# A change to a kernel

A Trainium2 kernel in raw Bass. Each change is traced through the code before it is run; then its result is given, and at the end why.

## The inputs

From the reference program:

~~~python
D_MODEL = 2048
BATCH = 1
SEQ = 256
DEPTH = 1
CHUNK = 64
N_META = 16
LEFT_PAD = CHUNK - N_META
Q_BLOCK = 128
MLA_HEADS = 16
Q_LORA = 512
KV_LORA = 512
QK_NOPE = 128
QK_ROPE = 64
V_HEAD = 128
MLA_WIDTH = MLA_HEADS * V_HEAD
MLA_SCALE = (QK_NOPE + QK_ROPE) ** -0.5
RET_HEADS = 8
RET_DK = 256
RET_DV = 256
RET_WIDTH = RET_HEADS * RET_DV
ROPE_BASE = 10000.0
IN_SIZES = (Q_LORA, KV_LORA, QK_ROPE, RET_HEADS * RET_DK, RET_HEADS * RET_DK, RET_WIDTH, RET_WIDTH, D_MODEL, D_MODEL)
IN_WIDTH = sum(IN_SIZES)
N_GROUPS = 4
EXPERTS_PER_GROUP = 8
N_EXPERTS = N_GROUPS * EXPERTS_PER_GROUP
TOP_K = 2
D_FF_EXPERT = 512
MOE_BLOCK = 128
ALPHA = (2.0 * DEPTH) ** 0.25
BETA = (8.0 * DEPTH) ** -0.25
LN_EPS = 1e-5
kernel_name = 'hybrid_mla_retention_hmoe_deepnorm'
_drawn_inputs = setup_inputs
def setup_inputs(seed: int = 0) -> dict:
    key = jax.random.key(seed)
    ks = jax.random.split(key, 24)
    f32 = jnp.float32
    def nrm(k, shape, scale):
        return jax.random.normal(k, shape, f32) * scale
    return {
        'x': nrm(ks[0], (BATCH, SEQ, D_MODEL), 1.0),
        'meta': nrm(ks[1], (N_META, D_MODEL), 1.0),
        'ln_in_g': 1.0 + nrm(ks[2], (D_MODEL,), 0.02),
        'ln_in_b': nrm(ks[3], (D_MODEL,), 0.02),
        'w_in': nrm(ks[4], (DEPTH, D_MODEL, IN_WIDTH), D_MODEL ** -0.5),
        'w_uq': nrm(ks[5], (DEPTH, Q_LORA, MLA_HEADS * (QK_NOPE + QK_ROPE)), Q_LORA ** -0.5),
        'w_ukv': nrm(ks[6], (DEPTH, KV_LORA, MLA_HEADS * (QK_NOPE + V_HEAD)), KV_LORA ** -0.5),
        'cq_g': 1.0 + nrm(ks[7], (DEPTH, Q_LORA), 0.02),
        'ckv_g': 1.0 + nrm(ks[8], (DEPTH, KV_LORA), 0.02),
        'ret_gn_g': 1.0 + nrm(ks[9], (DEPTH, RET_WIDTH), 0.02),
        'w_pa': nrm(ks[10], (DEPTH, MLA_WIDTH, D_MODEL), BETA * MLA_WIDTH ** -0.5),
        'w_pb': nrm(ks[11], (DEPTH, RET_WIDTH, D_MODEL), BETA * RET_WIDTH ** -0.5),
        'w_out': nrm(ks[12], (DEPTH, D_MODEL, D_MODEL), BETA * D_MODEL ** -0.5),
        'ln1_g': 1.0 + nrm(ks[13], (DEPTH, D_MODEL), 0.02),
        'ln1_b': nrm(ks[14], (DEPTH, D_MODEL), 0.02),
        'w_group': nrm(ks[15], (DEPTH, D_MODEL, N_GROUPS), D_MODEL ** -0.5),
        'b_group': nrm(ks[16], (DEPTH, N_GROUPS), 0.01),
        'w_expert': nrm(ks[17], (DEPTH, D_MODEL, N_EXPERTS), D_MODEL ** -0.5),
        'b_expert': nrm(ks[18], (DEPTH, N_EXPERTS), 0.01),
        'w1': nrm(ks[19], (DEPTH, N_EXPERTS, D_MODEL, D_FF_EXPERT), D_MODEL ** -0.5),
        'w3': nrm(ks[20], (DEPTH, N_EXPERTS, D_MODEL, D_FF_EXPERT), D_MODEL ** -0.5),
        'w2': nrm(ks[21], (DEPTH, N_EXPERTS, D_FF_EXPERT, D_MODEL), BETA * D_FF_EXPERT ** -0.5),
        'ln2_g': 1.0 + nrm(ks[22], (DEPTH, D_MODEL), 0.02),
        'ln2_b': nrm(ks[23], (DEPTH, D_MODEL), 0.02),
    }
def setup_inputs(seed=0):
    import zlib
    import numpy as np
    out = dict(_drawn_inputs(seed))
    spreads = {}
    factors = {'w_uq': 2.671,
     'cq_g': 8.0,
     'ckv_g': 8.0,
     'ret_gn_g': 32.166,
     'b_expert': 16.603,
     'ln2_g': 22.495,
     'ln2_b': 22.981,
     'b_group': 40.806}
    for name, (base, spread) in spreads.items():
        noise = np.random.default_rng([zlib.crc32(name.encode()), seed]).standard_normal(out[name].shape)
        drawn = base * np.exp(spread * noise) if base else spread * noise
        out[name] = __import__('jax').numpy.asarray(drawn.astype(out[name].dtype))
    for name, factor in factors.items():
        out[name] = (out[name] * factor).astype(out[name].dtype)
    return out
~~~

## The kernel

This version passes the check below. Parts that the changes do not touch are left out, as marked.

~~~python
from contextlib import ExitStack
import concourse.bass as bass
from concourse import mybir
F32 = mybir.dt.float32
F32R = mybir.dt.float32r
I32 = mybir.dt.int32
U32 = mybir.dt.uint32
ALU = mybir.AluOpType
ACT = mybir.ActivationFunctionType
AXX = mybir.AxisListType.X
P = 128
D_MODEL = 2048
KD = D_MODEL // P
N_META = 16
SEQ = 256
TT = SEQ // P
LT = N_META + SEQ
X0, X1 = N_META, N_META + P
EPS = 1e-5
ALPHA = 2.0 ** 0.25
H_MLA, NOPE, ROPE, VH = 16, 128, 64, 128
RANK = 512
KR = RANK // P
MLA_SCALE = (NOPE + ROPE) ** -0.5
# ... lines 25 to 28 left out
LAT_BANK, SS_BANK, LAT_C0 = (0, 4), (6, 5), (N_META, 0)
# ... lines 30 to 45 left out
N_KV = N_KR + 1
# ... lines 47 to 58 left out
        self.eng, self.sem, self.count, self.shift = eng, sem, 0, 0
    def after(self, ins):
        ins.then_inc(self.sem, 1)
        self.count += 1
        self.eng.wait_ge(self.sem, self.count + self.shift)
# ... lines 64 to 68 left out
def moe_trunk(nc, ins, out):
    ctx = ExitStack()
    base = (nc.sbuf_base + 63) // 64 * 64
    end = nc.sbuf_usable_end
    def place(name, shape, at, dtype=F32):
        size = 4
        for s in shape[1:]:
            size *= s
        assert base + at + size <= end, (name, base + at + size, end)
        return nc.alloc_sbuf_tensor_at(name, shape, dtype, offset=base + at)
    def sem(name):
        return ctx.enter_context(nc.semaphore(name))
    with ctx:
# ... lines 82 to 87 left out
        otl = place("otl", [P, KD, SEQ], 149504, F32R)
        xin = place("xin", [P, TT, D_MODEL], 133120)
        xme = place("xme", [N_META, D_MODEL], 149504)
        mrg = place("mrg", [P, TT, D_MODEL], 165888)
        cqh = place("cqh", [P, KR, LT], 165888, F32R)
        cql = place("cql", [P, KR, LT], 170240, F32R)
        ckh = place("ckh", [P, KR, LT], 174592, F32R)
        ckl = place("ckl", [P, KR, LT], 178944, F32R)
        ht_tmp = place("ht_tmp", [P, 4, LT], 32768)
        clat = place("clat", [P, 2, KR, LT], 133120)
        csq = place("csq", [P, 2, KR, LT], 141824)
        crs = place("crs", [P, 2, LT], 150528)
        krt = place("krt", [P, LT], 152704)
        krt2 = place("krt2", [P, LT], 153792)
        A0 = 32768
        KT0, KT1 = X0 + P, X1 + P
        kn = place("kn", [P, H_MLA, LT], A0)
        vm = place("vm", [P, H_MLA * VH], A0 + 17408)
        prob = place("prob", [P, 2, KT0 + KT1], A0 + 25600)
        pt = place("pt", [P, 2, 3 * P], A0 + 28928)
# ... lines 108 to 113 stand in the diff
        vx = place("vx", [P, TT, H_MLA * VH], 183296)
        ptm = place("ptm", [P, 2, SEQ], 199680)
        cos_a = place("cos_a", [P, LT], 201728)
        sin_a = place("sin_a", [P, LT], 202816)
        gate = place("gate", [P, TT, 512], 183296)
        gtmp = place("gtmp", [P, TT, 512], 187392)
        decay = place("decay", [P, H_RET, 2 * P], A0)
        decay_m = place("decay_m", [N_META, H_RET, SEQ], A0 + 8192)
        rk = place("rk", [P, 2, 2, LT], A0 + 16384)
        rq = place("rq", [P, 2, 2, SEQ], A0 + 20736)
        vt = place("vt", [P, 4, LT], A0 + 24832)
        rope_t = place("rope_t", [P, 2, 2, LT], A0 + 24832)
        R0 = 183296
        vn = place("vn", [P, TT, 2 * DK], R0)
        vnm = place("vnm", [P, 2 * DK], R0 + 4096)
        st = place("st", [P, 2, 3 * P], R0 + 6144)
        stm = place("stm", [P, 2, SEQ], R0 + 9216)
        sil = place("sil", [P, TT, 512], R0 + 11264)
        onat = place("onat", [P, 2, TT, DK], R0 + 15360)
        obt = place("obt", [P, 2, SEQ], R0 + 19456)
        K0 = 204800
        ident = place("ident", [P, P], K0)
        rot = place("rot", [P, P], K0 + 512)
        ones = place("ones", [P, P], K0 + 1024)
        cos_b = place("cos_b", [P, LT], K0 + 1536)
        sin_b = place("sin_b", [P, LT], K0 + 2624)
        kr = place("kr", [P, 2, LT], K0 + 3712)
        lngb = place("lngb", [P, 2, KD], K0 + 6336)
        lng, lnb = lngb[:, 0, :], lngb[:, 1, :]
        cg = place("cg", [P, 2, KR], K0 + 6464)
        gng = place("gng", [P, KD], K0 + 6496)
        bst = place("bst", [P, 3, 4, 6], K0 + 6560)
        mv = place("mv", [P, 3, 2], K0 + 6848)
        var = place("var", [P, 4], K0 + 6880)
        rstd = place("rstd", [P, 4], K0 + 6912)
        half = place("half", [P, 4], K0 + 6944)
        gst = place("gst", [P, TT, 6], K0 + 6976)
        gmv = place("gmv", [P, 2, TT, 2], K0 + 7040)
# ... lines 152 to 157 stand in the diff
        rs0 = place("rs0", [P, TT], K0 + 7840)
        xr = place("xr", [P, TT, D_MODEL], 98304)
        gr = place("gr", [P, 2, D_MODEL], 114688)
        ps = ctx.enter_context(nc.psum_tensor("ps", [P, 8, 512], F32))
        s_ident = sem("s_ident")
        s_const = sem("s_const")
        s_late = sem("s_late")
        s_first = sem("s_first")
        s_wh0 = sem("s_wh0")
        s_wl0 = sem("s_wl0")
        s_x = [sem(f"s_x{t}") for t in range(TT + 1)]
        s_zero = sem("s_zero")
        s_raw = [sem(f"s_raw{i}") for i in range(RING1)]
        s_wh = sem("s_wh")
        s_wl = sem("s_wl")
        s_wused = sem("s_wused")
        s_half = sem("s_half")
        s_var = sem("s_var")
        s_rstd = sem("s_rstd")
        s_xn = sem("s_xn")
        s_nmr = sem("s_nmr")
        s_xa = sem("s_xa")
        s_tab = sem("s_tab")
        s_tr = sem("s_tr")
        s_hv = sem("s_hv")
        s_hh = sem("s_hh")
        s_hl = sem("s_hl")
        s_lat = sem("s_lat")
        s_ss = sem("s_ss")
        s_sv = sem("s_sv")
        s_sq = sem("s_sq")
# ... lines 189 to 194 stand in the diff
        s_gt0 = sem("s_gt0")
        s_gc0 = sem("s_gc0")
        s_gst = sem("s_gst")
        s_rd = sem("s_rd")
        s_rx = [sem(f"s_rx{j}") for j in range(4)]
        s_dve = sem("s_dve")
        s_qc = sem("s_qc")
        s_kc = sem("s_kc")
        s_vc = sem("s_vc")
        s_rotd = sem("s_rotd")
        s_qr = sem("s_qr")
        s_sc = sem("s_sc")
        s_mx = sem("s_mx")
        s_ex = sem("s_ex")
        s_pn = sem("s_pn")
        s_pt = sem("s_pt")
        s_ptc = sem("s_ptc")
        s_pv = sem("s_pv")
        s_oa = sem("s_oa")
        s_g = sem("s_g")
# ... lines 215 to 231 left out
        def rows(w, u, c0, width=512):
            return w[512 * u:512 * (u + 1), bass.ds(c0, width)].rearrange("(k p) n -> p k n", p=P)
# ... lines 234 to 291 left out
        before = place("before", [P, P], K0 + 3072)
# ... lines 293 to 369 left out
        FIRST_BANK = (7, 6, 5, 4, 3, 2, 7, 6)
        G_FIRST = (8, 9, 10, 11, 16, 18, 20, 22)
        LAST_BANK = (0, 1, 6, 7)
        def sync_experts(sp):
            def load(turn, x, src):
# ... lines 375 to 380 left out
                else:
                    if n == RING2:
                        sp.wait_ge(s_h1, TT)
                        sp.wait_ge(s_lg, 1)
                        sp.dma_start(ln2g[:, :], ins["ln2_g"].broadcast_to([P, D_MODEL])).then_inc(s_ln2, 16)
# ... lines 386 to 423 left out
            sp.dma_start(ln2b[:, :], ins["ln2_b"].broadcast_to([P, D_MODEL])).then_inc(s_ln2b, 16)
# ... lines 425 to 430 left out
        def stage_constants(pool):
            pool.wait_ge(s_m, 9)
            for dst, src in ((ln1g[:, :], ins["ln1_g"].broadcast_to([P, D_MODEL])),
                             (ln1b[:, :], ins["ln1_b"].broadcast_to([P, D_MODEL])),
                             (wr[:, :, 0:N_GROUPS], ins["w_group"][0].rearrange("(k p) n -> p k n", p=P)),
                             (wr[:, :, N_GROUPS:], ins["w_expert"][0].rearrange("(k p) n -> p k n", p=P)),
                             (brt[:, 0:N_GROUPS], ins["b_group"].broadcast_to([P, N_GROUPS])),
                             (brt[:, N_GROUPS:], ins["b_expert"].broadcast_to([P, N_EXP])),
# ... lines 439 to 465 left out
        def scalar_experts(act):
# ... lines 467 to 475 left out
            def gathered(g, par, q, bank=None):
                act.wait_ge(s_gt, 8 * g + q + 1)
                nc.scalar.activation(xg[:, par, 2 * q:2 * q + 2, :, :],
                                     ps[:, bank or 7 - q % 2, :].rearrange("p (k a c) -> p k a c", k=2, a=2),
# ... lines 480 to 568 left out
        def vector_experts(dve, own):
# ... lines 570 to 596 left out
            def b3(v, n):
                return v.unsqueeze(2).broadcast_to([P, TT, n])
            def first_max(values, n, oh, tmp, top):
                own.after(nc.vector.tensor_reduce(top, values, AXX, ALU.max))
                own.after(nc.vector.tensor_tensor(tmp, values, b3(top, n), ALU.is_ge))
                own.after(nc.vector.scalar_tensor_tensor(tmp, tmp, -64.0, order[:, 0:n].unsqueeze(1).broadcast_to([P, TT, n]),
# ... lines 603 to 616 left out
            own.after(nc.vector.tensor_tensor(r1[:, :, 0:G], gl, brt[:, 0:G].unsqueeze(1).broadcast_to([P, TT, G]), ALU.add))
            first_max(r1[:, :, 0:G], G, ohg[:, :, :], r2[:, :, 0:G], rs[:, 0:2])
            own.after(nc.vector.tensor_scalar(gmask[:, :, :], ohg[:, :, :], -1.0, 1e30, ALU.add, ALU.mult))
            own.after(nc.vector.tensor_tensor(r1[:, :, :], el, brt[:, G:G + E].unsqueeze(1).broadcast_to([P, TT, E]), ALU.add))
            r14 = r1[:, :, :].rearrange("p t (g e) -> p t g e", g=G)
            own.after(nc.vector.tensor_tensor(r14, r14, gmask[:, :, :].unsqueeze(3).broadcast_to([P, TT, G, PER_GROUP]), ALU.add))
# ... lines 623 to 633 left out
            def gather_matrix(g, col):
                need(dve, s_gt, 8 * g)
                slots = slots2[:, :].rearrange("p (a s) -> p a s", a=2).unsqueeze(1).broadcast_to([P, TT, 2, SLOTS])
                ranks = rk_[:, :, bass.ds(col, 2)].unsqueeze(3).broadcast_to([P, TT, 2, SLOTS])
# ... lines 638 to 645 left out
            def combine_weights():
# ... lines 647 to 649 left out
                for k, oh in enumerate((oh1, oh2)):
# ... lines 651 to 671 left out
                own.after(nc.vector.tensor_tensor(wt[:, :, :], oh1[:, :, :], ex[:, :, 0:1].broadcast_to([P, TT, E]), ALU.mult))
                own.after(nc.vector.tensor_tensor(r2[:, :, :], oh2[:, :, :], ex[:, :, 1:2].broadcast_to([P, TT, E]), ALU.mult))
                own.after(nc.vector.tensor_tensor(wd[:, :, :, 0], wt[:, :, :], r2[:, :, :], ALU.add))
                dve.wait_ge(s_tok, 1)
                own.after(nc.vector.scalar_tensor_tensor(wd[:, :, :, 1], oh2[:, :, :], float(SEQ),
                                                         tokm[:, :].unsqueeze(2).broadcast_to([P, TT, E]),
                                                         ALU.mult, ALU.add))
                own.after(nc.vector.memset(beyond[:, :], float(OUTSIDE)))
            def select(turn, p):
                need(dve, s_hm, 2 * turn)
                slots = slots2[:, :].unsqueeze(1).unsqueeze(1).broadcast_to([P, TT, 2, 2 * SLOTS])
                ranks = rk_[:, :, bass.ds(2 * p, 2)].unsqueeze(3).broadcast_to([P, TT, 2, 2 * SLOTS])
# ... lines 684 to 802 left out
        def tensor_experts(pe, turn_stream, logits):
            for j in range(4):
                turn_stream(j)
            def keep_warm(count):
                for _ in range(count):
                    nc.tensor.matmul(ps[:, 4, 0:P], ones[:, :], ident[:, :], start=True, stop=True, skip_group_check=True)
# ... lines 809 to 815 left out
            def gather(g, q, *waits):
# ... lines 817 to 820 left out
                bank = ps[:, 7 - q % 2, :].rearrange("p (k a h s) -> p k a h s", k=2, a=2, h=2)
                for b in range(2):
                    for h, src in enumerate((xh1, xl1)):
                        for t in range(TT):
                            m = nc.tensor.matmul(bank[:, b, :, h, :], src[:, t, 2 * q + b, :],
                                                 pg[:, t, :].rearrange("p (a s) -> p a s", a=2),
                                                 start=t == 0, stop=t == 1, skip_group_check=True)
                m.then_inc(s_gt, 1)
            def first_gather(q, h):
                bank = ps[:, FIRST_BANK[q], :].rearrange("p (k a h s) -> p k a h s", k=2, a=2, h=2)
                for b in range(2):
                    for t in range(TT):
                        m = nc.tensor.matmul(bank[:, b, :, h, :], (xh1, xl1)[h][:, t, 2 * q + b, :],
                                             pg[:, t, :].rearrange("p (a s) -> p a s", a=2),
                                             start=t == 0, stop=t == 1, skip_group_check=True)
                if h:
                    m.then_inc(s_gt, 1)
            def unit(turn, x, pairs_, start, stop):
# ... lines 839 to 844 left out
                for i, (o, s, c) in enumerate(pairs_):
                    st, sp_ = (start and (i == 0 or not one)), (stop and (i == 3 or not one))
                    if raw:
                        m = nc.tensor.matmul(o, s.bitcast(F32), raw2[:, slot2(x), c:c + 512], start=st, stop=sp_,
                                             skip_group_check=True)
                    else:
                        nc.tensor.matmul(o, s, wh2[:, x % HELD, c:c + 512], start=st, stop=False, skip_group_check=True)
                        m = nc.tensor.matmul(o, s, wl2[:, slot2(x), c:c + 512], start=False, stop=sp_,
                                             skip_group_check=True)
# ... lines 854 to 859 left out
            def mix(turn, j, a, *waits):
# ... lines 861 to 865 left out
                for v in range(2):
                    for f in range(KF):
                        c = SLOTS * (4 * v + f)
                        nc.tensor.matmul(ps[:, 6, c:c + SLOTS], ab[:, v, P * f:P * (f + 1)], fold[:, :],
                                         start=True, stop=True, skip_group_check=True)
                for t in range(TT):
                    m = nc.tensor.matmul(ps[:, 7, 0:2], pd[:, t, a, :], wdc[:, t, a, :], start=t == 0, stop=t == 1,
                                         skip_group_check=True)
                m.then_inc(s_hm, 1)
            def pair(turn, par, first=False, early=False, last=False):
                for x in body(first):
# ... lines 877 to 892 left out
                    if early and k == 8:
                        pe.wait_ge(s_mxr, 1)
                        nc.tensor.transpose(ps[0:1, 5, 0:P], rs[:, 18:19], ident[:, :]).then_inc(s_mxt, 1)
# ... lines 896 to 968 left out
        def _(sp):
# ... lines 970 to 972 left out
            def job(n, turn, w, c0):
                for u in range(4):
                    load(n + u, turn, unit_view(raw1, (n + u) % RING1), rows(w, u, c0))
# ... lines 976 to 984 left out
            sp.dma_start(gscr.rearrange("a (k p) -> (a k) p", p=P), grow[:, :]).then_inc(s_gst, 16)
# ... lines 986 to 993 left out
            for g in range(MLA_PAIRS):
# ... lines 995 to 998 left out
                head = NOPE + ROPE
                for to, at, width in ((0, 0, head), (head + ROPE, head, NOPE), (head, head + NOPE, ROPE)):
# ... lines 1001 to 1008 left out
            with sp.Fori(1, RET_PAIRS + 1) as i:
                for j, c in enumerate((C_RK, C_RQ, C_RV, C_RG)):
# ... lines 1011 to 1015 left out
            sp.wait_ge(s_gst, 16)
            for j in range(4):
                c = slice(512 * j, 512 * (j + 1))
                sp.dma_start(xr[:, :, c], ins["x"][0, :, c].rearrange("(t p) n -> p t n", p=P)).then_inc(s_rx[j], 16)
                for v in range(2):
                    sp.dma_start(gr[:, v, c], gscr[v:v + 1, c].broadcast_to([P, 512])).then_inc(s_rx[j], 16)
# ... lines 1022 to 1024 left out
        def _(act):
# ... lines 1026 to 1046 left out
            def latent_hi(j, count):
                act.wait_ge(s_cn, KR * count)
                c = LAT_C0[j]
                nc.scalar.activation((cqh, ckh)[j][:, :, c:LT], csq[:, j, :, c:LT], ACT.Copy).then_inc(s_ch, 1)
            def key_copy(g):
                act.wait_ge(s_wused, N_KV + g + 1)
                b = 4 * (g % 2)
                nc.scalar.activation(kn[:, 2 * g:2 * g + 2, :], ps[:, b:b + 2, 0:LT], ACT.Copy).then_inc(s_kc, 1)
            def query_copy(g):
                act.wait_ge(s_wused, N_Q + g + 1)
                b = 2 * (g % 4)
                nc.scalar.activation(qro[:, 2 * g + 1, :], ps[:, b + 1, 0:SEQ], ACT.Copy).then_inc(s_qc, 1)
                nc.scalar.activation(qn[:, 2 * g:2 * g + 2, :], ps[:, b, :].rearrange("p (a q) -> p a q", a=2),
                                     ACT.Copy).then_inc(s_qc, 1)
            def softmax(h):
                act.wait_ge(s_mx, h + 1)
                need(act, s_pt, h - 1)
                for t, r, c0, c1 in SEEN:
                    e = nc.scalar.activation(prob[r, h % 2, c0:c1], ps[r, 4 + h % 2, c0:c1], ACT.Exp,
                                             bias=amax[r, h % 2, t:t + 1], scale=MLA_SCALE,
                                             accum_out=asum[r, h % 2, t:t + 1])
                e.then_inc(s_ex, 1)
            def transposed(h):
# ... lines 1070 to 1076 stand in the diff
                b = 2 * (c % 2)
                nc.scalar.activation(mrg[:, :, 512 * c:512 * (c + 1)], ps[:, b:b + 2, :], ACT.Sigmoid).then_inc(s_g, 1)
            act.wait_ge(s_half, 1)
            nc.scalar.activation(marks[:, 6:7], half[:, 0:1], ACT.Identity).then_inc(s_tab, 1)
            for i, (c, r, x) in enumerate(((TT, N_META, xme[:, :]), (0, P, xin[:, 0, :]))):
                act.wait_ge(s_nmr, i + 1)
                nc.scalar.activation(x, x, ACT.Identity, bias=nmr[0:r, c:c + 1], scale=rstd[0:r, c:c + 1]).then_inc(s_xa, 1)
            act.wait_ge(s_const, 16 * N_CONST)
            act.wait_ge(s_gt0, 1)
            nc.scalar.activation(grow[:, :], ps[0:2 * KD, 7, 0:P], ACT.Copy).then_inc(s_gc0, 1)
            for c in range(2):
                if c:
                    affine(0)
                act.wait_ge((s_first, s_raw[0])[c], 16)
                nc.scalar.activation(wh[:, 0, U // 2 * c:U // 2 * (c + 1)], raw1[:, 0, U // 2 * c:U // 2 * (c + 1)],
                                     ACT.Copy).then_inc((s_wh0, s_wh)[c], 1)
            affine(1)
            affine(2)
            affine(3)
            hi(1)
# ... lines 1097 to 1138 left out
            def values(g, x):
# ... lines 1140 to 1142 left out
                else:
                    nc.scalar.activation(vnm[0:N_META, :], ps[0:N_META, 6, :], ACT.Copy).then_inc(s_vn, 1)
# ... lines 1145 to 1189 left out
        def _(dve):
# ... lines 1191 to 1197 left out
            for c, s in enumerate((s_oa, s_ob, s_g, s_m)):
# ... lines 1199 to 1201 left out
            tiles = ((TT, N_META, xme[:, :]), (0, P, xin[:, 0, :]), (1, P, xin[:, 1, :]))
# ... lines 1203 to 1230 left out
                                        ALU.subtract).then_inc((s_wl0, s_wl)[c], 1)
            for b in range(2, 8):
                split_input(b)
                if b == 4:
                    lo(1)
            def mean_square(j, count):
                dve.wait_ge(s_ss, count)
                c = LAT_C0[j]
                nc.vector.tensor_scalar(crs[:, j, c:LT], ps[:, SS_BANK[j], c:LT], 1.0 / RANK, EPS, ALU.mult,
                                        ALU.add).then_inc(s_sv, 1)
            def scale_latents(j, count):
                dve.wait_ge(s_sq, count)
                c = LAT_C0[j]
                own.after(nc.vector.reciprocal(crs[:, j, c:LT], crs[:, j, c:LT]))
                for b in range(KR):
                    nc.vector.scalar_tensor_tensor(csq[:, j, b, c:LT], clat[:, j, b, c:LT], cg[:, j, b:b + 1],
                                                   crs[:, j, c:LT], ALU.mult, ALU.mult).then_inc(s_cn, 1)
            def latent_lo(j, count):
                dve.wait_ge(s_ch, count)
                h, l = ((cqh, cql), (ckh, ckl))[j]
# ... lines 1251 to 1256 stand in the diff
                own.after(nc.vector.tensor_tensor(krt[:, :], krt[:, :], cos_a[:, :], ALU.mult))
                for a in range(2):
                    r = slice(ROPE * a, ROPE * (a + 1))
                    k = nc.vector.tensor_tensor(kr[r, a, :], krt[r, :], krt2[r, :], ALU.add)
                k.then_inc(s_kr, 1)
            def value_copy(g):
# ... lines 1263 to 1269 stand in the diff
                raw, dst = qro[:, 2 * g + 1, :], qro[:, 2 * g, :]
                nc.vector.tensor_tensor(dst, ps[:, b, SEQ:2 * SEQ], sin_a[:, X0:LT], ALU.mult)
                own.after(nc.vector.tensor_tensor(raw, raw, cos_a[:, X0:LT], ALU.mult))
                nc.vector.tensor_tensor(dst, dst, raw, ALU.add).then_inc(s_qr, 1)
            def maxima(h):
                dve.wait_ge(s_sc, h + 1)
                need(dve, s_ex, h - 1)
                for t, r, c0, c1 in SEEN:
                    m = nc.vector.tensor_reduce(amax[r, h % 2, t:t + 1], ps[r, 4 + h % 2, c0:c1], AXX, ALU.max)
                own.after(m)
                nc.vector.tensor_scalar_mul(amax[:, h % 2, :], amax[:, h % 2, :], -MLA_SCALE).then_inc(s_mx, 1)
# ... lines 1281 to 1286 stand in the diff
                s.then_inc(s_pn, 1)
            def store_head(h):
                dve.wait_ge(s_pv, h + 1)
                src = ps[:, 6 + h % 2, 0:SEQ]
                own.after(nc.vector.tensor_scalar_mul(oth[:, h, :], src, 1.0))
                nc.vector.tensor_tensor(otl[:, h, :], src, oth[:, h, :].bitcast(F32), ALU.subtract).then_inc(s_oa, 1)
            def merge_a(c):
                dve.wait_ge(s_wused, N_PA + 4 * (c + 1))
                dve.wait_ge(s_g, c + 2)
                b, dst = 2 * (c % 2), mrg[:, :, 512 * c:512 * (c + 1)]
                nc.vector.tensor_tensor(dst, ps[:, b:b + 2, :], dst, ALU.mult).then_inc(s_m, 1)
            for n in range(N_GA):
                if n == N_CQ + 1:
                    mean_square(1, 1)
                if n == N_KV:
                    mean_square(0, 2)
                    rotary_key()
                if N_KV < n <= N_Q:
                    value_copy(n - N_KV - 1)
                if n >= N_Q + 2:
                    rotary_queries(n - N_Q - 2)
                lo(n + 2)
                if n < 2:
                    for b in range(4 * n + 8, 4 * n + 12):
                        split_input(b)
                if n == 2:
                    nc.vector.tensor_copy(rs0[:, :], rstd[:, 0:TT])
                    nc.vector.tensor_scalar_mul(nmu0[:, :], mv[:, 0:TT, 0], -1.0)
                    nc.vector.memset(kr[:, :, :], 0.0)
                if n == 3:
                    nc.vector.memset(ptm[:, :, :], 0.0)
                    nc.vector.memset(prob[:, :, :], 0.0)
                    own.after(nc.vector.memset(vm[:, :], 0.0))
                if n == N_CQ:
                    dve.wait_ge(s_late, 16 * N_LATE)
                if n == N_CQ + 1:
# ... lines 1323 to 1328 stand in the diff
                    latent_lo(0, 2)
            for i in range(H_MLA + 3):
                if i < 2:
                    rotary_queries(MLA_PAIRS - 2 + i)
                if i >= 3:
                    store_head(i - 3)
                if i < H_MLA + 2:
                    lo(N_GA + i + 2)
                if 1 <= i <= H_MLA:
                    maxima(i - 1)
                    probabilities(i - 1)
            nc.vector.memset(vnm[:, :], 0.0)
            nc.vector.memset(stm[:, :, :], 0.0).then_inc(s_zero, 1)
            for n in range(N_PA + 2, N_RET):
                lo(n + 2)
                if n >= N_PA + 4 and (n - N_PA) % 4 == 0:
                    merge_a((n - N_PA) // 4 - 1)
            merge_a(3)
            def merge_b(turn):
                dve.wait_ge(s_wused, N_GB + 8 * (turn + 1))
# ... lines 1349 to 1359 left out
            def rope(dst, banks, width, c0, done):
                x1, x2 = banks
                cb = cos_b[:, c0:LT].unsqueeze(1).broadcast_to([P, 2, width])
                sb_ = sin_b[:, c0:LT].unsqueeze(1).broadcast_to([P, 2, width])
# ... lines 1364 to 1370 left out
            def scores(g, x):
# ... lines 1372 to 1378 left out
                else:
                    nc.vector.tensor_tensor(stm[0:N_META, :, :], ps[0:N_META, 7, :].rearrange("p (a q) -> p a q", a=2),
# ... lines 1381 to 1428 left out
            def retention(turn, first=False):
                for k in range(16):
# ... lines 1431 to 1440 left out
                    if k == 8:
                        dve.wait_ge(s_wused, N_RET + 8 + 16 * turn)
                        rope(rq[:, :, :, :], (ps[:, 0:2, 0:SEQ], ps[:, 0:2, SEQ:2 * SEQ]), SEQ, X0, s_rqr)
# ... lines 1444 to 1481 left out
            def router_sums():
                G = N_GROUPS + N_EXP
                dve.wait_ge(s_c2, 16 * 12)
                for c, v in ((1, b1t), (0, g1t)):
                    own.after(nc.vector.tensor_tensor(gwr[:, :, :], wr[:, :, :],
                                                      v[:, :].unsqueeze(2).broadcast_to([P, KD, G]), ALU.mult))
# ... lines 1488 to 1506 left out
        def _(pool):
            pool.dma_start(ident[:, :], ins["ident"]).then_inc(s_ident, 16)
# ... lines 1509 to 1511 left out
            def inverse_roots(count, c0, c1):
                pool.wait_ge(s_var, count)
                nc.gpsimd.tensor_tensor(rstd[:, c0:c1], var[:, c0:c1], half[:, c0:c1], ALU.pow).then_inc(s_rstd, 1)
            def late(c0, c1):
                for dst, src in LATE[c0:c1]:
                    pool.dma_start(dst, src).then_inc(s_late, 16)
            late(0, 2)
            for i, c in enumerate((TT, 0)):
# ... lines 1520 to 1532 left out
        def _(pe):
            def t_unit(n, turn, u, banks, c0=0, width=LT, ready=None, turned=None):
# ... lines 1535 to 1538 left out
                for k in range(4):
# ... lines 1540 to 1543 left out
                    for b, (bank, col, opens) in enumerate(banks):
                        c = 512 * k + P * b
                        for j, (w, s) in enumerate(((wh, hth), (wh, htl), (wl, hth))):
                            m = nc.tensor.matmul(ps[:, bank, col:col + width], w[:, n % RING1, c:c + P],
                                                 s[:, 4 * u + k, c0:c0 + width],
                                                 start=opens and u == 0 and k == 0 and j == 0,
                                                 stop=u == 3 and k == 3 and j == 2, skip_group_check=True)
# ... lines 1551 to 1554 left out
            def n_unit(n, turn, u, bank, srcs, c0, between=None):
                sh, sl = srcs
                need(pe, s_wl, n + 1 + 4 * turn)
                for k in range(4):
                    if k and between:
                        between(4 * u + k - 1)
                    for t in range(TT):
                        c = c0 + P * t
                        for j, (s, w) in enumerate(((sh, wh), (sh, wl), (sl, wh))):
                            m = nc.tensor.matmul(ps[:, bank + t, :], s[:, 4 * u + k, c:c + P],
                                                 w[:, n % RING1, 512 * k:512 * (k + 1)],
                                                 start=u == 0 and k == 0 and j == 0,
                                                 stop=u == 3 and k == 3 and j == 2, skip_group_check=True)
# ... lines 1568 to 1571 left out
            def turn_first(b):
                need(pe, s_hv, b - 3)
                nc.tensor.transpose(ps[:, b % 4, 0:X0], xme[:, P * b:P * (b + 1)], ident[0:N_META, 0:N_META])
                nc.tensor.transpose(ps[:, b % 4, X0:X1], xin[:, 0, P * b:P * (b + 1)], ident[:, :])
            def turn_second(b):
                pe.wait_ge(s_xn, 1 if b < KD // 2 else 2)
                nc.tensor.transpose(ps[:, b % 4, X1:LT], xin[:, 1, P * b:P * (b + 1)], ident[:, :]).then_inc(s_tr, 1)
            def square_sums(j, count):
                pe.wait_ge(s_lat, count)
                for b in range(KR):
                    m = nc.tensor.matmul(ps[:, SS_BANK[j], LAT_C0[j]:LT], ones[:, :], csq[:, j, b, LAT_C0[j]:LT],
                                         start=b == 0, stop=b == KR - 1)
                m.then_inc(s_ss, 1)
            pe.wait_ge(s_ident, 16)
            for _ in range(20):
                nc.tensor.matmul(ps[:, 6, 0:P], ident[:, :], ident[:, :], start=True, stop=True, skip_group_check=True)
            pe.wait_ge(s_const, 16 * N_CONST)
            nc.tensor.transpose(ps[0:2 * KD, 7, 0:P], lngb[:, :, :].rearrange("p a k -> p (a k)"),
                                ident[:, :]).then_inc(s_gt0, 1)
# ... lines 1591 to 1595 left out
            for _ in range(8):
                nc.tensor.matmul(ps[:, 6, 0:P], ident[:, :], ident[:, :], start=True, stop=True, skip_group_check=True)
# ... lines 1598 to 1601 left out
            for u in range(4):
                t_unit(N_CQ + u, 0, u, [(b, X0, True) for b in range(4)], c0=X0, width=SEQ)
# ... lines 1604 to 1607 left out
            for k in range(KD):
                for j, (w, s) in enumerate(((wh, hth), (wh, htl), (wl, hth))):
                    m = nc.tensor.matmul(ps[:, 4, 0:LT], w[:, N_KR % RING1, P * k:P * (k + 1)], s[:, k, :],
                                         start=k == 0 and j == 0, stop=k == KD - 1 and j == 2)
            m.then_inc(s_wused, 1)
            square_sums(0, 2)
            pe.wait_ge(s_krc, 1)
            nc.tensor.matmul(ps[:, 7, 0:LT], rot[:, :], krt[:, :], start=True, stop=True).then_inc(s_krot, 1)
            def keys(g):
                n = N_KV + g
                pe.wait_ge(s_wl, n + 1)
                need(pe, s_kc, g - 1)
                if g == 1:
                    pe.wait_ge(s_sv, 2)
                for a in range(2):
                    for k in range(4):
                        c = 512 * k + 256 * a
                        for j, (w, s) in enumerate(((wh, ckh), (wh, ckl), (wl, ckh))):
                            nc.tensor.matmul(ps[:, 4 * (g % 2) + a, 0:LT], w[:, n % RING1, c:c + NOPE], s[:, k, :],
                                             start=k == 0 and j == 0, stop=k == 3 and j == 2)
            def values(g):
                n, bank = N_KV + g, 4 * (g % 2) + 2
                need(pe, s_vc, g - 1)
# ... lines 1631 to 1643 stand in the diff
                pe.wait_ge(s_wl, n + 1)
                if g < 4:
                    pe.wait_ge(s_kc, MLA_PAIRS - 1 + g // 2)
                    pe.wait_ge(s_vc, MLA_PAIRS - 1 + g // 2)
                else:
                    pe.wait_ge(s_qc, 2 * (g - 3))
                    pe.wait_ge(s_qr, g - 3)
                for b, col, opens, part in ((0, 0, True, 0), (0, SEQ, False, 2), (1, 0, True, 1)):
                    for k in range(4):
                        c = 384 * k + P * part
                        for j, (w, s) in enumerate(((wh, cqh), (wh, cql), (wl, cqh))):
                            m = nc.tensor.matmul(ps[:, bank + b, col:col + SEQ], w[:, n % RING1, c:c + P], s[:, k, X0:LT],
                                                 start=opens and k == 0 and j == 0, stop=k == 3 and j == 2,
                                                 skip_group_check=True)
                m.then_inc(s_wused, 1)
            def rotate(g):
                pe.wait_ge(s_qc, 2 * g + 1)
                nc.tensor.matmul(ps[:, 2 * (g % 4) + 1, SEQ:2 * SEQ], rot[:, :], qro[:, 2 * g + 1, :], start=True,
                                 stop=True, skip_group_check=True).then_inc(s_rotd, 1)
            def attend(h):
                g, a = divmod(h, 2)
                pe.wait_ge(s_qc, 2 * g + 2)
                pe.wait_ge(s_qr, g + 1 if h > 1 else MLA_PAIRS - 1)
                need(pe, s_ptc, h - 1)
                for t, (c0, kt) in enumerate(((0, KT0), (KT0, KT1))):
                    q = slice(P * t, P * (t + 1))
                    o = ps[:, 4 + h % 2, c0:c0 + kt]
                    nc.tensor.matmul(o, qn[:, h, q], kn[:, h, 0:kt], start=True, stop=False, skip_group_check=True)
                    m = nc.tensor.matmul(o, qro[:, 2 * g, q], kr[:, a, 0:kt], start=False, stop=True, skip_group_check=True)
                m.then_inc(s_sc, 1)
            def turn_probs(h):
                pe.wait_ge(s_pn, h + 1)
                if h < 2:
                    pe.wait_ge(s_qr, MLA_PAIRS)
                p_ = prob[:, h % 2, :]
                nc.tensor.transpose(ps[:, 4 + h % 2, 0:P], p_[:, X0:X1], ident[:, :])
# ... lines 1680 to 1687 stand in the diff
                pe.wait_ge(s_oa, h)
                o = ps[:, 6 + h % 2, 0:SEQ]
                v = slice(VH * h, VH * (h + 1))
                nc.tensor.matmul(o, vx[:, 0, v], pt[:, h % 2, 0:SEQ], start=True, stop=False, skip_group_check=True)
                nc.tensor.matmul(o, vm[:, v], ptm[:, h % 2, :], start=False, stop=False, skip_group_check=True)
                nc.tensor.matmul(o[:, P:SEQ], vx[:, 1, v], pt[:, h % 2, SEQ:3 * P], start=False, stop=True,
                                 skip_group_check=True).then_inc(s_pv, 1)
            pe.wait_ge(s_cl, 1)
            for g in range(MLA_PAIRS):
                keys(g)
                values(g)
            pe.wait_ge(s_cl, 2)
            for g in range(MLA_PAIRS):
                queries(g)
                if g:
                    rotate(g - 1)
            for i in range(H_MLA + 2):
                if i < H_MLA:
                    c, u = divmod(i, 4)
                    if u == 0 and c < 2:
# ... lines 1708 to 1710 left out
                    n_unit(N_GA + i, 0, u, 2 * (c % 2), (hth, htl), X0)
# ... lines 1712 to 1734 left out
            def gates(turn, first=False):
# ... lines 1736 to 1743 left out
                for u in range(4):
                    n_unit(N_GB + u, 2 * turn, u, 4, (hth, htl), X0, between if first else None)
# ... lines 1746 to 1751 left out
            def ret_values(g, x):
                r, c0, bank = ((P, X0, 6), (P, X1, 7), (N_META, 0, 6))[x]
# ... lines 1754 to 1758 left out
                for b in range(4):
                    m = nc.tensor.transpose(ps[0:r, bank, P * b:P * (b + 1)], vt[:, b, c0:c0 + r], ident[:, :])
                m.then_inc(s_task, 1)
            def ret_scores(g, a):
# ... lines 1763 to 1768 left out
                for c0, w, q0, key in ((0, SEQ, 0, X0), (SEQ, P, P, X1)):
                    for d in range(2):
                        m = nc.tensor.matmul(ps[:, 7 - a, c0:c0 + w], rk[:, a, d, key:key + P], rq[:, a, d, q0:SEQ],
                                             start=d == 0, stop=d == 1, skip_group_check=True)
                m.then_inc(s_task, 1)
            def ret_meta_scores(g):
                pe.wait_ge(s_std, 3 * g + 1)
                for a in range(2):
                    for d in range(2):
                        m = nc.tensor.matmul(ps[0:N_META, 7, SEQ * a:SEQ * (a + 1)], rk[:, a, d, 0:X0],
                                             rq[:, a, d, :], start=d == 0, stop=d == 1, skip_group_check=True)
                m.then_inc(s_task, 1)
            def retain(g, a):
                pe.wait_ge(s_std, 3 * g + 3)
                v = slice(DK * a, DK * (a + 1))
                for t in range(TT):
                    o = ps[:, 6 + a, DK * t:DK * (t + 1)]
                    nc.tensor.matmul(o, stm[:, a, P * t:P * (t + 1)], vnm[:, v], start=True, stop=False,
                                     skip_group_check=True)
                    m = nc.tensor.matmul(o, st[:, a, P * t:P * (t + 1)], vn[:, 0, v], start=False, stop=t == 0,
                                         skip_group_check=True)
                m = nc.tensor.matmul(o, st[:, a, 2 * P:3 * P], vn[:, 1, v], start=False, stop=True,
                                     skip_group_check=True)
                m.then_inc(s_task, 1)
            def turn_head(g, a):
                pe.wait_ge(s_on, 2 * g + a + 1)
                for c in range(2):
                    for t in range(TT):
                        m = nc.tensor.transpose(ps[:, 6 + a, SEQ * c + P * t:SEQ * c + P * (t + 1)],
                                                onat[:, a, t, P * c:P * (c + 1)], ident[:, :])
# ... lines 1799 to 1810 left out
            def retention(turn, first=False):
                for k in range(16):
# ... lines 1813 to 1823 left out
                    elif k < 8:
                        t_unit(n, 4 * turn, u, [(0, 0, True), (0, SEQ, False), (1, 0, True), (1, SEQ, False)],
                               c0=X0, width=SEQ)
                    else:
                        n_unit(n, 4 * turn, u, 0, (hth, htl), X0)
# ... lines 1829 to 1837 left out
            for b in range(KD):
                need(pe, s_mtl, b - 7)
                for t in range(TT):
                    m = nc.tensor.transpose(ps[:, b % 8, P * t:P * (t + 1)], mrg[:, t, P * b:P * (b + 1)],
                                            ident[:, :])
                m.then_inc(s_mt, 1)
            pe.wait_ge(s_mtl, KD)
            def turn_stream(j):
                pe.wait_ge(s_co, 2 * j + 2)
                for t in range(TT):
                    for b in range(4):
                        m = nc.tensor.transpose(ps[:, 2 * j + b // 2, SEQ * (b % 2) + P * t:SEQ * (b % 2) + P * (t + 1)],
                                                mrg[:, t, 512 * j + P * b:512 * j + P * (b + 1)], ident[:, :])
                m.then_inc(s_yt, 1)
            def logits(j):
                pe.wait_ge(s_ytc, j + 1)
                for t in range(TT):
                    for b in range(4 * j, 4 * j + 4):
                        m = nc.tensor.matmul(ps[:, t, 0:N_GROUPS + N_EXP], yt[:, b, P * t:P * (t + 1)], gwr[:, b, :],
                                             start=b == 0, stop=b == KD - 1, skip_group_check=True)
                if j == 3:
                    m.then_inc(s_lg, 1)
            for j in range(4):
                bank = 2 * j
                if j == 3:
                    pe.wait_ge(s_wsc, 1)
                for u in range(4):
                    n = N_OUT + 4 * j + u
                    pe.wait_ge(s_wl, n + 1)
                    for k in range(4):
                        for t in range(TT):
                            for s, w in ((oth, wh), (oth, wl), (otl, wh)):
                                m = nc.tensor.matmul(ps[:, bank + t, :], s[:, 4 * u + k, P * t:P * (t + 1)],
                                                     w[:, n % RING1, 512 * k:512 * (k + 1)],
                                                     start=u == 0 and k == 0 and s is oth and w is wh,
                                                     stop=u == 3 and k == 3, skip_group_check=True)
# ... lines 1874 to 1882 left out
def tables(np):
# ... lines 1884 to 1900 left out
    out["ident"] = np.eye(P, dtype=f)
# ... lines 1902 to 1912 left out
    m = np.arange(N_META)[:, None, None]
    n = np.arange(SEQ)[None, None, :]
    out["decay_m"] = (np.exp((N_META + n - m) * lg) * DK ** -0.5).astype(f)
# ... lines 1916 to 1940 left out
~~~

## The check

Each version is built for the chip and then run in the instruction-level simulator with its race detector on. The run must end, and the outputs must be finite and agree with the reference within bounds. A version can fail by a data race, a semaphore race, a deadlock, NaN or inf, wrong values, a read of memory that it has not written, or a refusal by the build. The simulator fills memory that was never written with NaN and refuses most reads of bytes that still belong to an earlier tile.

## Change 1, to the kernel above

~~~diff
--- before.py
+++ after.py
@@ -108,6 +108,7 @@
         SEEN = [(t, slice(64 * c, 64 * (c + 1)), KT0 * t, KT0 * t + (KT0, KT1)[t] - 64 * (1 - c))
                 for t in range(TT) for c in range(2)]
         amax = place("amax", [P, 2, TT], A0 + 32000)
+        pdup = place("pdup", [P, 2, TT, 2 * N_META], 182272)
         asum = place("asum", [P, 2, TT], A0 + 32032)
         qn = place("qn", [P, H_MLA, SEQ], 133120)
         qro = place("qro", [P, H_MLA, SEQ], 149504)
@@ -152,6 +153,7 @@
         marks = place("marks", [P, 8], K0 + 7808)
         gap = place("gap", [P, 1], K0 + 7072 + 512)
         grow = place("grow", [2 * KD, P], K0 + 7072)
+        ckm = place("ckm", [P, KR, 2 * N_META], K0 + 7072, F32R)
         nmu0 = place("nmu0", [P, TT], K0 + 7776)
         negm = place("negm", [P, TT + 1], K0 + 7872)
         nmr = place("nmr", [P, TT + 1], K0 + 7904)
@@ -189,6 +191,7 @@
         s_cn = sem("s_cn")
         s_ch = sem("s_ch")
         s_cl = sem("s_cl")
+        s_ckm = sem("s_ckm")
         s_krc = sem("s_krc")
         s_krot = sem("s_krot")
         s_kr = sem("s_kr")
@@ -1070,7 +1073,7 @@
                 act.wait_ge(s_pt, h + 1)
                 need(act, s_pv, h - 1)
                 nc.scalar.activation(pt[:, h % 2, :], ps[:, 4 + h % 2, 0:3 * P], ACT.Copy)
-                nc.scalar.activation(ptm[0:N_META, h % 2, :], ps[0:N_META, 6 + h % 2, SEQ:2 * SEQ],
+                nc.scalar.activation(ptm[0:2 * N_META, h % 2, :], ps[0:2 * N_META, 6 + h % 2, SEQ:2 * SEQ],
                                      ACT.Copy).then_inc(s_ptc, 1)
             def sigmoid_a(c):
                 act.wait_ge(s_wused, N_GA + 4 * (c + 1))
@@ -1251,6 +1254,12 @@
                 c = LAT_C0[j]
                 nc.vector.tensor_tensor(l[:, :, c:LT], csq[:, j, :, c:LT], h[:, :, c:LT].bitcast(F32),
                                         ALU.subtract).then_inc(s_cl, 1)
+            def meta_latents():
+                dve.wait_ge(s_gst, 16)
+                dve.wait_ge(s_cl, 1)
+                for c, v in ((0, ckh), (N_META, ckl)):
+                    m = nc.vector.tensor_copy(ckm[:, :, c:c + N_META], v[:, :, 0:N_META].bitcast(F32))
+                m.then_inc(s_ckm, 1)
             def rotary_key():
                 dve.wait_ge(s_krot, 1)
                 own.after(nc.vector.tensor_tensor(krt2[:, :], ps[:, 7, 0:LT], sin_a[:, :], ALU.mult))
@@ -1263,7 +1272,7 @@
                 dve.wait_ge(s_wused, N_KV + g + 1)
                 b, c = 4 * (g % 2), 2 * VH * g
                 nc.vector.tensor_copy(vx[:, :, c:c + 2 * VH], ps[:, b + 2, :].rearrange("p (t c) -> p t c", t=TT))
-                nc.vector.tensor_copy(vm[0:N_META, c:c + 2 * VH], ps[0:N_META, b + 3, 0:2 * VH]).then_inc(s_vc, 1)
+                nc.vector.tensor_copy(vm[0:2 * N_META, c:c + 2 * VH], ps[0:2 * N_META, b + 3, 0:2 * VH]).then_inc(s_vc, 1)
             def rotary_queries(g):
                 dve.wait_ge(s_rotd, g + 1)
                 b = 2 * (g % 4) + 1
@@ -1281,6 +1290,11 @@
             def probabilities(h):
                 dve.wait_ge(s_ex, h + 1)
                 own.after(nc.vector.reciprocal(asum[:, h % 2, :], asum[:, h % 2, :]))
+                for t, c0 in enumerate((0, KT0)):
+                    s = nc.vector.tensor_scalar_mul(
+                        pdup[:, h % 2, t, :].rearrange("p (a c) -> p a c", a=2),
+                        prob[:, h % 2, c0:c0 + N_META].unsqueeze(1).broadcast_to([P, 2, N_META]), asum[:, h % 2, t:t + 1])
+                own.after(s)
                 for t, (c0, c1) in enumerate(((0, KT0), (KT0, KT0 + KT1))):
                     s = nc.vector.tensor_scalar_mul(prob[:, h % 2, c0:c1], prob[:, h % 2, c0:c1],
                                                     asum[:, h % 2, t:t + 1])
@@ -1323,6 +1337,7 @@
                     scale_latents(1, 1)
                 if n == N_CQ + 2:
                     latent_lo(1, 1)
+                    meta_latents()
                 if n == N_KV:
                     scale_latents(0, 2)
                 if n == N_KV + 1:
@@ -1631,13 +1646,20 @@
                 if g == 1:
                     pe.wait_ge(s_kr, 1)
                 w4 = [w[:, n % RING1, :].rearrange("p (k a c) -> p k a c", k=4, a=2) for w in (wh, wl)]
-                for r, b, col, c, opens in ((P, 0, 0, X0, True), (P, 0, 2 * VH, X1, False), (N_META, 1, 0, 0, True)):
+                for col, c, opens in ((0, X0, True), (2 * VH, X1, False)):
                     for k in range(4):
                         for j, (s, w) in enumerate(((ckh, w4[0]), (ckh, w4[1]), (ckl, w4[0]))):
-                            m = nc.tensor.matmul(ps[0:r, bank + b, col:col + 2 * VH], s[:, k, c:c + r],
-                                                 w[:, k, :, NOPE:NOPE + VH],
-                                                 start=opens and k == 0 and j == 0, stop=k == 3 and j == 2,
-                                                 skip_group_check=True)
+                            nc.tensor.matmul(ps[:, bank, col:col + 2 * VH], s[:, k, c:c + P],
+                                             w[:, k, :, NOPE:NOPE + VH],
+                                             start=opens and k == 0 and j == 0, stop=k == 3 and j == 2,
+                                             skip_group_check=True)
+                if g == 0:
+                    pe.wait_ge(s_ckm, 1)
+                for k in range(4):
+                    for j, w in enumerate(w4):
+                        m = nc.tensor.matmul(ps[0:2 * N_META, bank + 1, 0:2 * VH], ckm[:, k, :],
+                                             w[:, k, :, NOPE:NOPE + VH], start=k == 0 and j == 0,
+                                             stop=k == 3 and j == 1, skip_group_check=True)
                 m.then_inc(s_wused, 1)
             def queries(g):
                 n, bank = N_Q + g, 2 * (g % 4)
@@ -1680,8 +1702,8 @@
                 nc.tensor.transpose(ps[:, 4 + h % 2, P:2 * P], p_[:, KT0 + X0:KT0 + X1], ident[:, :])
                 nc.tensor.transpose(ps[:, 4 + h % 2, 2 * P:3 * P], p_[:, KT0 + X1:KT0 + LT], ident[:, :])
                 for t in range(TT):
-                    m = nc.tensor.transpose(ps[0:N_META, 6 + h % 2, SEQ + P * t:SEQ + P * (t + 1)],
-                                            p_[:, KT0 * t:KT0 * t + N_META], ident[:, :])
+                    m = nc.tensor.transpose(ps[0:2 * N_META, 6 + h % 2, SEQ + P * t:SEQ + P * (t + 1)],
+                                            pdup[:, h % 2, t, :], ident[:, :])
                 m.then_inc(s_pt, 1)
             def weigh(h):
                 pe.wait_ge(s_ptc, h + 1)
~~~

### Trace

1. The diff, hunk by hunk.
 - `pdup` [P,2,2,32] F32 is placed at 182272.
 - `ckm` [P,4,32] F32R is placed at K0+7072, the address of `grow`.
 - Semaphore `s_ckm` is added.
 - ScalarE's copy into `ptm` widens from 16 to 32 partitions, from bank 6+h%2, columns 256 to 511.
 - `meta_latents()` is new on VectorE: it waits `s_gst` and `s_cl`, copies ckh and ckl meta columns into `ckm`, and increments `s_ckm`.
 - `value_copy` writes 32 rows of `vm` from bank b+3.
 - `probabilities` gains two multiplies into `pdup` and an `own.after`.
 - The VectorE loop calls `meta_latents()` at n == N_CQ+2.
 - `values(g)` on TensorE splits: token rows as before, meta rows as 8 matmuls of `ckm` against wh and wl.
 - `turn_probs` transposes `pdup` to 32 rows.

2. Space of `pdup`. Its size is 2*2*32*4 = 512 bytes, so it covers 182272 to 182784. `mrg` starts at 165888 and is 2*2048*4 = 16384 bytes, ending at 182272 exactly. `vx` starts at 183296. `ckl` covers 178944 to 178944+4352 = 183296, so `pdup` sits on the tail of `ckl`. Are all reads of `ckl` finished before `pdup` is first written?
 `ckl` is read by `keys` and `values` on TensorE and by the new copy on VectorE. `probabilities(0)` waits `s_ex` 1; ScalarE's softmax waits `s_mx`; `maxima` waits `s_sc`, which a matmul of `attend(0)` increments after every `keys` and `values` call. The TensorE page of the Trainium skill says matmuls complete in program order, so the chain covers those reads. The VectorE copy finished before `s_ckm` let `values(0)` run. The overlap is ordered.

3. Space of `ckm`. Its size is 4*32*4 = 512 bytes, K0+7072 to K0+7584. `gmv` is 2*2*2*4 = 32 bytes from K0+7040, ending at 7072; `gap` starts at 7584. Only `grow` shares the bytes. ScalarE writes `grow` and increments `s_gc0`; the store `sp.dma_start(gscr..., grow[:, :])` increments `s_gst` by 16. `dve.wait_ge(s_gst, 16)` therefore follows the end of the DMA's read; the full 16 is what the DMA page requires. After that, `xr` and `gr` are read from DRAM, not `grow`.

4. Can the new `s_gst` wait hang VectorE? The store is issued on the SP queue before `for g in range(MLA_PAIRS)`, hence before any load of unit N_KV or later. Lines 976 to 984 are left out; they can hold loads up to unit N_KR = N_KV-1. N_CQ is followed by four units (`N_CQ + u`), and N_KV = N_KR+1, so N_KR appears to be N_CQ+4. At n = N_CQ+2, `lo(n + 2)` runs first and that is unit N_CQ+4 itself, already needing its load before `meta_latents`. Any loads in front of the store are therefore at or below one VectorE has already consumed. TensorE is not held either: `s_ckm` is first waited in `values(0)`, after `s_cl` 1 from the same spot of the VectorE program. No cycle is visible.

5. Contents of `ckm`. `latent_lo(1, 1)` increments `s_cl` to 1 immediately before, and the copy waits 1, so the same-engine read of `ckl` is synchronised. `ckh` was covered by `dve.wait_ge(s_ch, count)` inside `latent_lo`. LAT_C0[1] is 0, so columns 0 to 15 are really written for j = 1. Copies go c = 0 from ckh and c = 16 from ckl, filling all 32 columns in each k. The second copy carries `s_ckm`; VectorE is a strict FIFO, so the first has finished too. The output dtype F32R matches the matmul with wh and wl, and ckh and ckl already hold F32R values, so the copy loses nothing.

6. Does the arithmetic survive? Before: ckh·wh + ckh·wl + ckl·wh in rows 0 to 15. Now rows 0 to 15 hold ckh·(wh+wl), rows 16 to 31 ckl·(wh+wl). `weigh` contracts `vm` with `ptm` over all 128 partitions. If `ptm` rows 16 to 31 repeat rows 0 to 15, the sum is p·(hi+lo), with ckl·wl added, a tiny improvement. Rows 32 upward stay zero from the memsets at n == 3, long before n = N_KV+1.

7. `values(g)` trips. g = 0: bank 2 for tokens, bank 3 for meta; output [32, 256], stationary [128, 32], moving [128, 2, 128], so 256 columns in one bank. Start is only at k = 0, j = 0; stop at k = 3, j = 1. g = 1 uses banks 6 and 7, g = 7 likewise. `need(pe, s_vc, g - 1)` releases the pair used at g-2. The output fills quadrant 0 exactly, and `value_copy` reads 32 rows all written. `m` is the last meta matmul, so `s_wused` marks all the unit's work.

8. `probabilities(h)`. `own.after(reciprocal)` precedes the scalar read of `asum`. For t = 0 the source is prob columns 0 to 15, for t = 1 columns 144 to 159, each repeated by a zero-step dim to [P,2,16]; the output view is also [P,2,16], giving the required repeat. Is `prob` rescaled in place before `pdup` has read it? `own.after(s)` waits in between, so values are multiplied once in each buffer. SEEN covers those columns in all 128 rows (both 64-row halves).

9. Reuse of `pdup[:, h%2]`. h = 0 and 1 use fresh halves. At h = 2, overwriting needs `turn_probs(0)` finished: softmax(2) has `need(act, s_pt, 1)`, and VectorE waits `s_ex` 3. h = 15 is the same with `s_pt` 14. `turn_probs` waits `s_pn` h+1, incremented by a VectorE op behind the `pdup` multiplies.

10. The transpose: in [128, 32], identity [128, 128], out [32, 128] at columns 256 and 384 of bank 6+h%2. Does the extra height hit another access? Rows 16 to 31 belong to the quadrant rows 0 to 15 already occupied. VectorE's `store_head(h-2)` reads that bank; it runs at loop i = h+1 ahead of `probabilities(h)`, whose `s_pn` TensorE awaits. ScalarE's copy waits `s_pt`, reads 32 written rows, and `need(act, s_pv, h - 1)` guards `ptm`. TensorE's `weigh(h)` waits `s_ptc`, so TensorE and ScalarE stay apart in the bank.

11. Weighing. No fault was found. The riskiest access is `ckm` over `grow`, closed by `dve.wait_ge(s_gst, 16)`; second is `pdup` over `ckl`, closed by the chain through `s_sc`, `s_mx` and `s_ex`. What remains open is left-out placements and SP lines. The forecast is that the version should pass.

Verdict before the run: it passes the check (chance of passing: 88 in 100).

### Result

The version passed the check. It also gave the right result on a Trainium2 chip.

## Why change 1 passed

A near version was refused by the build:

~~~text
AssertionError: matmul: the stationary operand (lhsT) lowers to [[832, 128], [0, 2], [1, 16]], which must be a [K, M] pattern with exactly one free dimension (got 3 dims including the partition dim); slice or rearrange lhsT so its free dims merge (the compiler back end: "RHS AP can only have one free dimension")
  line 1955, in kernel: moe_trunk(nc, args, out)
  line 1541, in moe_trunk: @block.tensor
  line 1739, in _: turn_probs(i - 1)
  line 1699, in turn_probs: m = nc.tensor.transpose(ps[0:2 * N_META, 6 + h % 2, SEQ + P * t:SEQ + P * (t + 1)],
~~~

From that version to this one:

~~~diff
--- before.py
+++ after.py
@@ -109,4 +109,5 @@
                 for t in range(TT) for c in range(2)]
         amax = place("amax", [P, 2, TT], A0 + 32000)
+        pdup = place("pdup", [P, 2, TT, 2 * N_META], 182272)
         asum = place("asum", [P, 2, TT], A0 + 32032)
         qn = place("qn", [P, H_MLA, SEQ], 133120)
@@ -1290,4 +1291,9 @@
                 dve.wait_ge(s_ex, h + 1)
                 own.after(nc.vector.reciprocal(asum[:, h % 2, :], asum[:, h % 2, :]))
+                for t, c0 in enumerate((0, KT0)):
+                    s = nc.vector.tensor_scalar_mul(
+                        pdup[:, h % 2, t, :].rearrange("p (a c) -> p a c", a=2),
+                        prob[:, h % 2, c0:c0 + N_META].unsqueeze(1).broadcast_to([P, 2, N_META]), asum[:, h % 2, t:t + 1])
+                own.after(s)
                 for t, (c0, c1) in enumerate(((0, KT0), (KT0, KT0 + KT1))):
                     s = nc.vector.tensor_scalar_mul(prob[:, h % 2, c0:c1], prob[:, h % 2, c0:c1],
@@ -1698,6 +1704,5 @@
                 for t in range(TT):
                     m = nc.tensor.transpose(ps[0:2 * N_META, 6 + h % 2, SEQ + P * t:SEQ + P * (t + 1)],
-                                            p_[:, KT0 * t:KT0 * t + N_META].unsqueeze(1).broadcast_to([P, 2, N_META]),
-                                            ident[:, :])
+                                            pdup[:, h % 2, t, :], ident[:, :])
                 m.then_inc(s_pt, 1)
             def weigh(h):
~~~

The place most easily broken is the transpose that must deliver each meta probability twice, in rows 0 to 15 and again in rows 16 to 31. The natural spelling repeats the columns by a zero step inside the operand. The near version did that with `.unsqueeze(1).broadcast_to([P, 2, N_META])` on `p_`, and the build stopped in `turn_probs`. The stationary operand lowered to [[832, 128], [0, 2], [1, 16]], with two free dims, and the message demands exactly one. A step of 0 over 2 and a step of 1 over 16 cannot merge. That rule comes from the message.

The passing version moves the repeat to VectorE. `tensor_scalar_mul` reads the same broadcast as a tensor input and writes it out into `pdup`, so `pdup[:, h % 2, t, :]` is 32 adjacent elements, one free dim.

The copy brings its own risks, and the code closes them. `own.after(s)` lets both copies finish before `prob` is scaled in place, so neither buffer is scaled twice. `pdup` covers 182272 to 182784, inside the tail of `ckl`; the chain `s_sc`, `s_mx`, `s_ex` puts its first write after every `keys` and `values` matmul. `need(act, s_pt, h - 1)` guards the reuse of a half, and `s_pn` orders the transpose after the write.

The trace in hindsight. Steps 2, 8 and 9 decided most of it: recounted, `pdup` is 512 bytes, `mrg` ends at 182272, `ckl` ends at 183296, and half 0 is rewritten at h = 2 only after `s_pt` 1. Step 10 gives the transpose as "in [128, 32]" but never asks whether that operand has a single free dim, which is what the near version failed on. Step 4 rested on left-out lines: "N_KR appears to be N_CQ+4" is a guess, and the SP loads in front of the store are not printed. The pass settles that the `s_gst` wait causes no hang in the simulated run, and that run reported no race on the bytes shared with `grow` and `ckl`.

To carry over. When a change duplicates columns of a matmul or transpose operand, check whether the stationary pattern still merges to one free dimension; if a zero-step repeat prevents that, look for a written-out copy and trace the ordering of the copy's own buffer.
